# A change to a kernel

A Trainium2 kernel in raw Bass. Each change is traced through the code before it is run; then its result is given, and at the end why.

## The inputs

From the reference program:

~~~python
D_MODEL = 1024
BATCH = 1
SEQ = 256
DEPTH = 2
N_MIXERS = 2
N_RWKV_LAYERS = (DEPTH + 1) // 2
N_DSA_LAYERS = DEPTH // 2
N_META = 16
D_FF = 2816
NORM_EPS = 1e-6
HEAD_DIM = 64
ROPE_DIM = HEAD_DIM // 4
ROPE_THETA = 500000.0
RWKV_HEADS = D_MODEL // HEAD_DIM
D_DECAY_LORA = 64
D_AAA_LORA = 64
D_GATE_LORA = 160
RWKV_LN_EPS = 64e-5
ATT_HEADS = D_MODEL // HEAD_DIM
ATT_KV_HEADS = 4
ATT_GROUP = ATT_HEADS // ATT_KV_HEADS
IDX_HEADS = 8
IDX_DIM = 64
TOPK_MAX = 256
Q_BLOCK = 128
ATT_Q_W = ATT_HEADS * HEAD_DIM
ATT_KV_W = ATT_KV_HEADS * HEAD_DIM
IDX_Q_W = IDX_HEADS * IDX_DIM
ATT_SPLITS = (ATT_Q_W, ATT_Q_W + ATT_KV_W, ATT_Q_W + 2 * ATT_KV_W,
              ATT_Q_W + 2 * ATT_KV_W + IDX_Q_W, ATT_Q_W + 2 * ATT_KV_W + IDX_Q_W + IDX_DIM)
ATT_IN_W = ATT_Q_W + 2 * ATT_KV_W + IDX_Q_W + IDX_DIM + IDX_HEADS
DEPTH_2 = 1
HEAD_DIM_A = 64
N_HEADS_A = 8
WIDTH_A = N_HEADS_A * HEAD_DIM_A
DILATED_BRANCHES = ((128, 1), (512, 4), (2048, 16))
N_HEADS_B = 8
def setup_inputs(seed=0):
    out = dict(first_inputs(seed))
    for name, value in second_inputs(seed + 1).items():
        if name != "x":
            out[name + "_2"] = value
    return out
def setup_inputs(seed=0):
    import zlib
    import numpy as np
    out = dict(_drawn_inputs(seed))
    spreads = {}
    factors = {'rk_w1': 3.436,
     'rk_w2': 3.603,
     'rk_k_k': 3.227,
     'rk_lnx_g': 2.735,
     'at_q_g': 8.0,
     'at_k_g': 8.0,
     'norm_mix_g_2': 3.861,
     'qnorm_a_g_2': 8.0,
     'knorm_a_g_2': 7.873,
     'cq_norm_g_2': 8.0,
     'ckv_norm_g_2': 7.044,
     'qnorm_b_g_2': 8.0,
     'knorm_b_g_2': 8.0,
     'norm_ffn_g_2': 4.856}
    for name, (base, spread) in spreads.items():
        noise = np.random.default_rng([zlib.crc32(name.encode()), seed]).standard_normal(out[name].shape)
        drawn = base * np.exp(spread * noise) if base else spread * noise
        out[name] = __import__('jax').numpy.asarray(drawn.astype(out[name].dtype))
    for name, factor in factors.items():
        out[name] = (out[name] * factor).astype(out[name].dtype)
    return out
~~~

## The kernel

This version passes the check below. Parts that the changes do not touch are left out, as marked.

~~~python
import math
from contextlib import ExitStack, contextmanager
import numpy as np
import concourse.bass as bass
from concourse import mybir
F32 = mybir.dt.float32
F32R = mybir.dt.float32r
I32 = mybir.dt.int32
ALU = mybir.AluOpType
ACT = mybir.ActivationFunctionType
AX = mybir.AxisListType
D = 1024
KC = D // 128
META = 16
SEQ = 256
T = META + SEQ
FF = 2816
FC = FF // 128
# ... lines 19 to 29 left out
NEG = -1.0e30
CAP = 3.0e38
TAKEN = -3.4e38
STAGES = [
    ("f0_in", 22, 22, 2048), ("f0_dn", 16, 8, 1408),
    ("rk_k", 4, 4, 2048), ("lora_wa", 1, 1, 1024), ("rk_r", 4, 4, 2048), ("wa2", 1, 8, 1024),
    ("lora_g", 1, 1, 1280), ("rk_v", 4, 4, 2048),
    ("g2", 1, 4, 2048), ("rk_o", 4, 4, 2048),
    ("f1_in", 22, 22, 2048), ("f1_dn", 16, 8, 1408),
    ("f2_in", 22, 22, 2048), ("f2_dn", 16, 8, 1408),
    ("at_tail", 1, 1, 1024), ("at_qi", 2, 2, 2048), ("at_k", 1, 1, 2048), ("at_q", 4, 4, 2048),
# ... lines 41 to 47 stand in the diff
_u = _g = 0
for _name, _n, _m, _w in STAGES:
    U0[_name], G0[_name], UN[_name], GN[_name], UW[_name] = _u, _g, _n, _m, _w
    _u += _n
    _g += _m
UNITS = _u
RAW = 4
SPL = 2
def halves(w):
    cut = 1024 if w > 1024 else w // 2
    return (slice(0, cut), slice(cut, w))
# ... lines 59 to 71 left out
def shape_constants():
# ... lines 73 to 77 left out
    c["sel"] = np.zeros((128, 88), np.float32)
    c["sel"][np.arange(128), 30 + half] = 1.0
    for g, hd in enumerate(ROPE_ORDER):
        c["sel"][32 * g:32 * g + 32, 60 + hd] = 1.0
# ... lines 82 to 127 left out
    heads = np.repeat(np.arange(16), 64)
    rope = [4 * (g // 4) + ROPE_ORDER[g % 4] for g in np.repeat(np.arange(8), 32)]
    c["spread"] = (np.arange(16)[:, None] == np.concatenate([heads, rope])[None, :]).astype(np.float32)
# ... lines 131 to 143 left out
class Link:
# ... lines 145 to 157 left out
    def loop(self, times, per):
        first = self.n
        with self.eng.Fori(0, times) as i:
            self.i, self.per = i, per
            yield i
            assert self.n - first == per, f"steps {self.n - first}, not {per}"
# ... lines 164 to 178 left out
SPLITS = [("f0", 8), ("m0", 8), ("m1", 8), ("m2", 8), ("m3", 8), ("m4", 8), ("m5", 8), ("ro", 8),
          ("f1", 8), ("f2", 8), ("at", 8), ("f3", 8), ("b", 8), ("cq", 3), ("ckv", 1), ("ff", 8)]
X0, XM0 = {}, {}
_x = _m = 0
for _name, _n in SPLITS:
    X0[_name], XM0[_name] = _x, _m
    _x += _n
    _m += 0 if _name == "ro" else _n
NORMS = [(_name, 8) for _name in ("f0", "rk", "f1", "f2", "at", "f3", "b", "ff")]
# ... lines 188 to 192 left out
def build(nc, t):
    ctx = ExitStack()
    with ctx:
        used = [0]
        class Region:
            def __init__(self, start):
                self.here = start
            def __call__(self, name, shape, dtype=F32):
                size = 4 * int(np.prod(shape[1:]))
                x = nc.alloc_sbuf_tensor_at(name, shape, dtype, offset=self.here)
                self.here += (size + 31) // 32 * 32
                used[0] = max(used[0], self.here)
                return x
        def sem(name):
            return ctx.enter_context(nc.semaphore(name))
        keep = Region((nc.sbuf_base + 63) // 32 * 32)
        keep_at = keep.here
# ... lines 210 to 216 left out
        sel = keep("sel", [128, 88])
# ... lines 218 to 221 left out
        arena = keep.here
        xr = Region(arena)
# ... lines 224 to 226 left out
        after_x0 = xr.here
        xh[1] = xr("xh1", [128, KC, T], F32R)
        xl[1] = xr("xl1", [128, KC, T], F32R)
        after_x1 = xr.here
        ff = Region(after_x0)
        hid_h = ff("hid_h", [128, FC * T], F32R)
        hid_l = ff("hid_l", [128, FC * T], F32R)
        upg = ff("upg", [128, 2, T])
        sig = ff("sig", [128, 2, T])
        ff = Region(after_x0)
        hid2_h = ff("hid2_h", [128, 32 * SEQ], F32R)
        hid2_l = ff("hid2_l", [128, 32 * SEQ], F32R)
        act2 = ff("act2", [128, 2, 2, SEQ])
        hidf2 = ff("hidf2", [128, 2, 2, SEQ])
        outt = ff("outt", [128, KC, SEQ])
        rk = Region(after_x1)
        hn = rk("hn", [128, KC, T])
        xx = rk("xx", [128, KC, T])
        in_x2 = Region(rk.here)
        xh.append(in_x2("xh2", [128, KC, T], F32R))
        xl.append(in_x2("xl2", [128, KC, T], F32R))
        AR = Region(after_x0)("AR", [128, KC, NB, 2, BLK])
        after_ar = after_x0 + 4 * 2 * KC * TP
        r2 = Region(after_ar)
# ... lines 251 to 253 left out
        rk.here = gam_at = r2.here
        R_ = rk("R_", [128, KC, TP])
        A_ = rk("A_", [128, KC, TP])
        Gam = Region(gam_at)("Gam", [128, KC, NCH, HD])
        lh_at = rk.here
        lh = rk("lh", [128, T])
        lh_h = rk("lh_h", [128, T], F32R)
        lh_l = rk("lh_l", [128, T], F32R)
        gh = rk("gh", [80, 2, T])
        lh_end = rk.here
        gh_h = rk("gh_h", [128, 2, T], F32R)
        gh_l = rk("gh_l", [128, 2, T], F32R)
        wend = rk("wend", [128, KC, NCH])
        masks = rk("masks", [128, 7 * CH + 3 * BLK + HD])
        K_ = rk("K_", [128, KC, TP])
        bv_at = rk.here
        BV = rk("BV", [128, KC, 2, TP])
        B_, V_ = BV[:, :, 0, :], BV[:, :, 1, :]
        in_x3 = Region(bv_at)
        xh.append(in_x3("xh3", [128, KC, T], F32R))
        xl.append(in_x3("xl3", [128, KC, T], F32R))
        GG = Region(bv_at)("GG", [128, KC, NCH, HD])
        w_at = rk.here
        W_ = rk("W_", [128, KC, TP])
        bonus = Region(w_at)("bonus", [128, KC, T])
        early = Region(w_at)
# ... lines 280 to 282 left out
        assert w_at >= after_x0 + 4 * (2 * FC * T + 4 * T) and early.here <= rk.here
        in_x0 = Region(arena)
        in_x0("gn_squares", [128, KC, TP])
        kden = in_x0("kden", [128, T])
        knorm = Region(lh_at)("knorm", [128, T])
        at_top = Region(rk.here)
        wst = at_top("wst", [128, TP])
        lessk = at_top("lessk", [128, KC])
        tok4, kb, mrb, lt, uz, xt, xx3, lm, qq = [], [], [], [], [], [], [], [], []
        low_, mid, top, in_lh = Region(arena), Region(after_ar), Region(rk.here), Region(lh_at)
# ... lines 293 to 296 left out
        for p, (k_at, m_at, x_at, l_at) in enumerate(((low_,) * 4, (mid,) * 4, (mid,) * 4, (mid, in_lh, top, in_lh))):
            tok4.append(Region(four[p])(f"tok{p}", [BLK, 2, NB, 5, HD]))
            kb.append(k_at(f"kb{p}", [BLK, 2, NB, 2 * BLK]))
            mrb.append(m_at(f"mrb{p}", [BLK, 2, NB * BLK]))
            uz.append(Region(x_at.here)(f"uz{p}", [BLK, 2, NB, 2 * HD]))
# ... lines 302 to 307 left out
        in_low = Region(arena)
        S_ = [in_low(f"S{e}", [128, KC, HD]) for e in range(2)]
        assert low_.here <= after_x0 and mid.here <= gam_at and in_lh.here <= lh_end
        ds_ = Region(after_x1)
        rot_a = ds_("rot_a", [128, 128])
        cs_a = ds_("cs_a", [128, 2, T])
        cap = ds_("cap", [128, 2, T])
        qT = ds_("qT", [128, 8, SEQ])
        kT = ds_("kT", [128, 2, T])
        qiT = ds_("qiT", [128, 4, SEQ])
        kiT = ds_("kiT", [128, T])
        tailr = ds_("tailr", [128, T])
        vt = ds_("vt", [128, 3, 256])
        wit = ds_("wit", [128, 2, 8])
        rel = ds_("rel", [128, 2, 2, T])
        score = ds_("score", [128, 2, T])
        taken = [ds_(f"taken{i}", [128, 2, T]) for i in range(2)]
        m8 = ds_("m8", [128, 8])
        rcol_a = ds_("rcol_a", [128, 3, 4])
        sqk = ds_("sqk", [128, 2, T])
        sqq = ds_("sqq", [128, 8, SEQ])
        hinvk = ds_("hinvk", [128, T])
        hinvq = ds_("hinvq", [128, SEQ])
        rta = ds_("rta", [128, 2, T])
        lga = ds_("lga", [128, 2, 2, T])
        pra = ds_("pra", [128, 2, 2, T])
        prna = ds_("prna", [128, 2, 2, T])
        ptsa = ds_("ptsa", [128, 2, 2, 384])
        amin = ds_("amin", [128, 32])
        asuma = ds_("asuma", [128, 32])
        ainva = ds_("ainva", [128, 32])
        b2 = Region(after_x1)
        qka = b2("qka", [128, 8, SEQ])
        vat = b2("vat", [128, 2, 512])
        lath = b2("lath", [128, 8, SEQ], F32R)
        latl = b2("latl", [128, 8, SEQ], F32R)
        rings = b2.here
        craw = b2("craw", [128, 2, 2, SEQ])
        squares = Region(rings)("squares", [128, 8, SEQ])
        b2.here = rings + 4 * 8 * SEQ
        kr = b2("kr", [128, SEQ])
        kg = b2("kg", [128, SEQ])
        krs = b2("krs", [32, SEQ])
        lgb = Region(b2.here)("lgb", [128, 2, 2, SEQ])
        ksq = b2("ksq", [128, 4, SEQ])
        krot = b2("krot", [128, SEQ])
        qn = b2("qn", [128, 4, SEQ])
        qr = b2("qr", [128, 2, SEQ])
        qg = b2("qg", [128, 2, SEQ])
        kn = b2("kn", [128, 4, SEQ])
        krf = b2("krf", [128, 2, SEQ])
        vbt = b2("vbt", [128, 2, 512])
        hinva = b2("hinva", [16, SEQ])
        hinvb = b2("hinvb", [8, SEQ])
        prb = Region(b2.here)("prb", [128, 2, 2, SEQ])
        bt = [b2(f"bt{n}", [128, 2, SEQ]) for n in range(2)]
        cvr = b2("cvr", [128, SEQ])
        ccol = b2("ccol", [128, 2, 4])
        ccol2 = b2("ccol2", [128, 2, 4])
        fq = b2("fq", [128, 2, 8])
        fneg = b2("fneg", [128, 2, 8])
        gqk = b2("gqk", [128, 1])
        rcol_c = b2("rcol_c", [128, 2, 4])
        rcol_b = b2("rcol_b", [128, 2, 4])
        bmin = b2("bmin", [128, 32])
        bbias = b2("bbias", [128, 32])
        bsum = b2("bsum", [128, 32])
        binv = b2("binv", [128, 32])
        tb = Region(max(b2.here, after_x0 + 4 * (2 * FC * T + 12 * T)))
        bias = tb("bias", [128, 8, 256])
        causal = tb("causal", [128, 256])
        rot_b = tb("rot_b", [128, 128])
        cs_b = tb("cs_b", [128, 2, SEQ])
        posi = tb("posi", [128, SEQ], I32)
        posf = tb("posf", [128, SEQ])
        ang = tb("ang", [128, SEQ])
        red = tb("red", [128, SEQ])
        freq = tb("freq", [128, 2])
        spread = tb("spread", [16, 1280])
# ... lines 387 to 392 stand in the diff
        def by_head(tile, rows=16):
            return sel[:, 30 - 2 * tile:30 - 2 * tile + rows]
        def row(r, rows, m):
            return ident[0:rows, r:r + 1].broadcast_to([rows, m])
        s_raw = [sem(f"raw_arrived{i}") for i in range(RAW)]
        s_hi = sem("hi_split")
        s_lo = sem("lo_split")
        s_unit = sem("unit_used")
        s_free = sem("group_drained")
        s_xm = sem("x_made")
        s_xh = sem("x_high")
        s_x = sem("x_low")
# ... lines 405 to 466 left out
        b_sqk, b_sqq, b_sumk, b_sumq = sem("k_squared"), sem("q_squared"), sem("k_summed"), sem("q_summed")
        b_qg, b_rotd, b_f, b_om = (sem("q_rope_gain"), sem("rope_added"), sem("query_factor"),
# ... lines 469 to 495 left out
        def _(sp):
# ... lines 497 to 502 left out
            def load(name):
                src, w, u0 = t["w_" + name], UW[name], U0[name]
                def body(us, i):
                    for u in us:
                        U = u0 + u
                        arrived, split = val(16 * (U // RAW), i, 16), val(2 * (U - RAW + 1), i, 8)
                        s = src[u] if i is None else src[bass.ds(i * 4 + u, 1)].rearrange("o p w -> (o p) w")
# ... lines 510 to 620 left out
        def _(pe):
# ... lines 622 to 637 left out
            def project(name, n, b, x, norm=None, straight=0, wide=False, between=None):
                def first_two():
# ... lines 640 to 642 left out
                    for k in range(KC):
                        pe.wait_ge(s_x, X0[x] + k + 1)
# ... lines 645 to 651 left out
                def body(us, i):
                    for u in us:
# ... lines 654 to 660 left out
                        for mi in range(2):
# ... lines 662 to 664 left out
                            for k in range(KC):
                                if x and u == 0 and mi == 0:
                                    pe.wait_ge(s_x, X0[x] + k + 1)
# ... lines 668 to 712 left out
            norm_sum("rk", T)
# ... lines 714 to 718 left out
            for mi, b in ((0, 2), (1, 0)):
                for k in range(KC):
                    pe.wait_ge(s_x, X0[f"m{1 + mi}"] + k + 1)
# ... lines 722 to 739 left out
            pe.wait_ge(s_x, X0["m5"] + KC)
            pe.wait_ge(s_kksq, 1)
            for c in range(KC):
                last = mm(PS[0:16, 4, 0:T], by_head(c), ktmp[:, c, 0:T], start=c == 0, stop=c == KC - 1)
# ... lines 744 to 747 left out
            for mi in range(2):
                for k in range(KC):
                    pe.wait_ge(s_x, X0["m4"] + k + 1)
# ... lines 751 to 982 left out
            for c in range(KC):
                pe.wait_ge(s_ysq, c + 1)
                last = mm(PS[0:16, 6, 0:T], by_head(c), A_[:, c, 0:T], start=c == 0, stop=c == KC - 1)
# ... lines 986 to 1012 left out
            for k in range(KC):
                if k in (0, 4):
                    pe.wait_ge(s_lo, 2 * U + k // 4 + 1)
                pe.wait_ge(s_x, X0["at"] + k + 1)
# ... lines 1017 to 1051 left out
            def query_sum(u):
                pe.wait_ge(s_hsq, u + 2)
                for t_ in (2 * u, 2 * u + 1):
                    last = mm(PS[0:16, 6, 0:SEQ], by_head(t_), sqq[:, t_, :], start=t_ == 0, stop=t_ == 7)
# ... lines 1056 to 1089 left out
            for t_ in range(2):
                last = mm(PS[0:4, 4, 0:T], by_head(t_, 4), sqk[:, t_, :], start=t_ == 0, stop=t_ == 1)
# ... lines 1092 to 1218 left out
            def b_pairs(name, u, norm=None):
                U, G = U0[name] + u, G0[name] + u
                for mi in range(2):
                    pe.wait_ge(s_lo, 2 * U + mi + 1)
                    if mi == 0:
                        pe.wait_ge(s_free, G - 1)
                    for k in range(KC):
                        if norm and mi == 0:
                            pe.wait_ge(s_x, X0["b"] + k + 1)
                        c = mi * 1024 + k * 128
                        last = products(PS[:, G % 2, mi * SEQ:mi * SEQ + SEQ], weights(U, ALLR, slice(c, c + 128)),
                                        (xh[0][:, k, 0:SEQ], xl[0][:, k, 0:SEQ]), k == 0, k == KC - 1)
                    last.then_inc(s_unit, 1)
# ... lines 1232 to 1238 stand in the diff
                for k in range(4 * q, 4 * q + 4):
                    for j in range(2):
                        tb_ = slice(j * 128, j * 128 + 128)
                        last = products(PS[:, G % 2, j * 256:j * 256 + 256], weights(U, ALLR, slice(k * 256, k * 256 + 256)),
                                        (xh[0][:, k, tb_], xl[0][:, k, tb_]), k == 0 and j == 0, k == KC - 1, tokens=True,
                                        skip_group_check=True)
                last.then_inc(s_unit, 1)
            def b_queries(u, q):
                U, G = U0["b_uq"] + u, G0["b_uq"] + u
                pe.wait_ge(s_lo, 2 * U + q + 1)
                if q == 0:
                    pe.wait_ge(s_free, G - 1)
                for k in range(4 * q, (4, 6)[q]):
                    for mi in range(2):
                        c = k * 256 + mi * 128
                        last = products(PS[:, G % 2, mi * SEQ:mi * SEQ + SEQ], weights(U, ALLR, slice(c, c + 128)),
                                        (lath[:, k, :], latl[:, k, :]), k == 0 and mi == 0, k == 5, skip_group_check=True)
                last.then_inc(s_unit, 1)
            def b_keys(g):
                U, G = U0["b_ukv"], G0["b_ukv"] + g
# ... lines 1259 to 1265 left out
            def b_latent_values(j):
                U, G = U0["b_ukv"], G0["b_ukv"] + 2 + j
                pe.wait_ge(s_free, G - 1)
                tb_ = slice(j * 128, j * 128 + 128)
                for k in range(2):
                    c = k * 1024 + 512
                    last = products(PS[:, G % 2, 0:512], weights(U, ALLR, slice(c, c + 512)),
                                    (lath[:, 6 + k, tb_], latl[:, 6 + k, tb_]), k == 0, k == 1, tokens=True)
# ... lines 1274 to 1288 left out
            def scores(J):
                p_, b = J % 8 // 2, J % 2
                nk = 128 * (b + 1)
                tb_ = slice(128 * b, 128 * b + 128)
                for e in range(2):
                    if J:
                        pe.wait_ge(s_lg, 2 * J - 1 + e)
                    r = slice(64 * e, 64 * e + 64)
                    if J < 8:
                        mm(PS[:, 4 + e, 0:nk], qka[r, p_, tb_], qka[r, 4 + p_, 0:nk], start=True, stop=True).then_inc(s_lgm, 1)
                    else:
                        mm(PS[:, 4 + e, 0:nk], qn[r, p_, tb_], kn[r, p_, 0:nk], start=True, stop=False)
                if J >= 8:
                    for e in range(2):
                        r = slice(64 * e + 32 * (p_ % 2), 64 * e + 32 * (p_ % 2) + 32)
                        mm(PS[:, 4 + e, 0:nk], qr[r, p_ // 2, tb_], krf[r, p_ // 2, 0:nk], start=False, stop=True).then_inc(s_lgm, 1)
            def transposes(J):
                pe.wait_ge(s_prn, 2 * J + 2)
                if J:
                    pe.wait_ge(s_pte, J)
                for e in range(2):
                    for n in range(J % 2 + 1):
                        last = nc.tensor.transpose(PS[:, 6, e * 256 + n * 128:e * 256 + n * 128 + 128],
                                                   prnb[:, J % 2, e, n * 128:n * 128 + 128], ident[:, :])
                last.then_inc(s_ptm, 1)
            def values(J):
                pe.wait_ge(s_pte, J + 1)
                if J:
                    pe.wait_ge(s_ol, J)
                p_, b, v_ = J % 8 // 2, J % 2, vat if J < 8 else vbt
                for n in range(b + 1):
                    for e in range(2):
                        g = 64 * (2 * p_ + e)
                        last = mm(PS[64 * e:64 * e + 64, 7, 0:128], v_[:, n, g:g + 64],
                                  ptb[:, J % 2, e, n * 128:n * 128 + 128], start=n == 0, stop=n == b)
                last.then_inc(s_om, 1)
            def attend(J):
                if J + 1 < 16:
                    scores(J + 1)
                if 0 <= J - 1 < 16:
# ... lines 1329 to 1334 stand in the diff
            U, G = U0["b_tail"], G0["b_tail"]
            pe.wait_ge(s_lo, 2 * U + 2)
            pe.wait_ge(s_free, G - 1)
            for k in range(KC):
                last = products(PS[:, G % 2, 0:SEQ], weights(U, ALLR, slice(k * 128, k * 128 + 128)),
                                (xh[0][:, k, 0:SEQ], xl[0][:, k, 0:SEQ]), k == 0, k == KC - 1)
            last.then_inc(s_unit, 2)
            for j in range(2):
                last = mm(PS[:, 7, 4 * j:4 * j + 4], rstd[:, j * 128:j * 128 + 128], ident[:, 0:4],
                          start=True, stop=True)
# ... lines 1345 to 1366 left out
            U = U0["b_ukv"]
            pe.wait_ge(s_lo, 2 * U + 2)
            pe.wait_ge(s_x, X0["ckv"] + 1)
            b_keys(0)
            b_keys(1)
            for j in range(8):
                if j % 2 == 0:
                    pe.wait_ge(s_hsq, AT5 + j // 2 + 1)
                last = mm(PS[0:16, 2, 0:SEQ], by_head(j), squares[:, j, :], start=j == 0, stop=j == 7)
# ... lines 1376 to 1378 left out
            pe.wait_ge(b_rotd, 1)
            pe.wait_ge(b_sqk, 1)
            mm(PS[0:8, 3, 0:SEQ], ones[0:32, 0:8], krs[:, :], start=True, stop=False)
            for j in range(4):
                if j % 2 == 0:
                    pe.wait_ge(b_sqk, 2 + j // 2)
                last = mm(PS[0:8, 3, 0:SEQ], by_head(j, 8), ksq[:, j, :], start=False, stop=j == 3)
            last.then_inc(b_sumk, 1)
            b_values(0, 0)
# ... lines 1388 to 1394 left out
            b_values(0, 1)
            pe.wait_ge(s_hinv, AT2 + 2)
            for q in range(2):
                last = mm(PS[:, 2, q * SEQ:q * SEQ + SEQ], spread_rope(q), hinvb[:, :], start=True, stop=True)
            last.then_inc(s_hb, 1)
            for n in range(2):
                if n:
                    pe.wait_ge(s_hsc, AT5 + 5)
                for q in range(2):
                    last = mm(PS[:, 3 - n, q * SEQ:q * SEQ + SEQ], spread_two(8, 2 * n + q), hinvb[:, :], start=True, stop=True)
# ... lines 1405 to 1445 stand in the diff
            attend(9)
            b_output(0, 0, (2,))
            b_output(0, 1, (2,))
            attend(10)
            attend(11)
            b_output(0, 0, (3,)).then_inc(s_unit, 1)
            b_output(0, 1, (3,)).then_inc(s_unit, 2)
            attend(12)
            attend(13)
            b_output(1, 0, (0,))
            b_output(1, 1, (0,))
            attend(14)
            attend(15)
            b_output(1, 0, (1,)).then_inc(s_unit, 1)
            b_output(1, 1, (1,))
            attend(16)
            values(15)
# ... lines 1463 to 1470 left out
            project("b_ff1", SEQ, 0, "ff", norm="ff", straight=4)
# ... lines 1472 to 1479 left out
        def _(dve):
# ... lines 1481 to 1524 left out
            def swiglu(f):
# ... lines 1526 to 1542 left out
                def third(u, i):
                    dve.wait_ge(s_hhi, val(hb + u + 1, i, 4))
                    o = slice(u * T, u * T + n) if i is None else bass.ds(i * (4 * T) + u * T, n)
# ... lines 1546 to 1561 left out
            def residual(name, n, w, units, factor, norm, g, split, last=False):
                per = 8 if w == 2 else 2
                def chunk(m, i):
                    return hv(n, m)[:, 0, :] if i is None else h[:, bass.ds(i * per + m, 1), T - n:T].rearrange("p o n -> p (o n)")
                def add(m, i):
# ... lines 1567 to 1588 left out
                    if m >= 2:
                        dve.wait_ge(s_x, val(X0[split] + m - 1, i, per))
                    gm = col(g + m) if i is None else vec[:, bass.ds(i * per + (g + m), 1)]
                    v.tensor_scalar(xg(m, n), x, gm, None, ALU.mult).then_inc(s_xm, 1)
                def after_act(m, i):
                    if g is not None:
                        dve.wait_ge(s_xh, val(X0[split] + m + 1, i, per))
                        o = slice(m, m + 1) if i is None else bass.ds(i * per + m, 1)
                        low(xl[0][:, o, 0:n].rearrange("p o n -> p (o n)"), xg(m, n),
                            xh[0][:, o, 0:n].rearrange("p o n -> p (o n)"), s_x)
# ... lines 1599 to 1608 left out
            def split_input(name, b, made, n, chunks=range(KC), at0=0):
                for k in chunks:
                    dve.wait_ge(s_xh, X0[name] + k - at0 + 1)
                    low(xl[b][:, k, 0:n], made(k), xh[b][:, k, 0:n], s_x)
# ... lines 1613 to 1640 left out
            for m in range(KC + 1):
                if m in (0, 4):
                    dve.wait_ge(s_h[m // 4], 16)
                if m < KC:
                    if m >= 2:
                        dve.wait_ge(s_x, m - 1)
                    v.tensor_scalar(xg(m, T), h[:, m, :], col(gain["f0"] + m), None, ALU.mult).then_inc(s_xm, 1)
                if m:
# ... lines 1649 to 1651 left out
                    low(xl[0][:, m - 1, :], xg(m - 1, T), xh[0][:, m - 1, :], s_x)
            swiglu("f0")
            residual("f0_dn", T, 1, 2, 0.5, "rk", None, None)
            dve.wait_ge(s_ssa, 8 * N0["rk"] + 8)
            rms("rk", T)
# ... lines 1657 to 1665 left out
            def mix(s, half):
# ... lines 1667 to 1671 left out
                for c in range(4 * half, 4 * half + 4):
                    n = X0[f"m{s}"] + c
                    if n >= X0["m0"] + 4:
                        dve.wait_ge(s_x, n - 3)
                    v.scalar_tensor_tensor(mixed_chunk(c), xx[:, c, :], col(VEC["rk_mix"] + 8 * which + c), hn[:, c, :],
                                           ALU.mult, ALU.add).then_inc(s_xm, 1)
                for c in range(4 * half, 4 * half + 4):
                    dve.wait_ge(s_xh, X0[f"m{s}"] + c + 1)
                    low(xl[b][:, c, :], mixed_chunk(c), xh[b][:, c, :], s_x)
# ... lines 1681 to 1947 left out
            norms, values = bank(G0["at_o"]), bank(G0["at_o"] + 1)
# ... lines 1949 to 1980 left out
            for j in range(19):
# ... lines 1982 to 1985 left out
                if 0 <= j - 3 < 16:
# ... lines 1987 to 1989 left out
                    low(xl[1][:, c // 2, o], PS[:, values + c % 2, 0:128], xh[1][:, c // 2, o], a_ol)
# ... lines 1991 to 2001 left out
            def latent_low(g):
                dve.wait_ge(s_xh, X0["cq"] + g + 1)
                low(latl[:, 2 * g:2 * g + 2, :], scaled_latent(g), lath[:, 2 * g:2 * g + 2, :], s_x)
            for u in range(4):
# ... lines 2006 to 2010 left out
                if u >= 2:
                    dve.wait_ge(s_xh, X0["cq"] + u - 1)
# ... lines 2013 to 2045 left out
            v.tensor_tensor(krot[:, :], krot[:, :], PS[:, 3, 0:SEQ], ALU.add).then_inc(b_rotd, 1)
            drain_normed("b_ka", 1, qka[:, 6:8, :])
            dve.wait_ge(s_cinv, 1)
            for g in range(2):
                dve.wait_ge(s_part, 11 + g)
                v.tensor_tensor(kn[:, 2 * g:2 * g + 2, :], chunk_pair(G0["b_ukv"] + g),
# ... lines 2052 to 2057 left out
            for j in range(2):
                G = G0["b_ukv"] + 2 + j
                dve.wait_ge(*((s_unit, 2 * (U0["b_ukv"] + 1)) if j else (s_part, 13)))
                v.tensor_scalar(vbt[:, j, :], PS[:, G % 2, 0:512], rcol_c[:, j, 0:1], None, ALU.mult).then_inc(s_free, 1)
            dve.wait_ge(s_hroot, AT2 + 1)
            v.reciprocal(hinva[:, :], hinva[:, :]).then_inc(s_hinv, 1)
            dve.wait_ge(b_sumk, 1)
            v.tensor_scalar(hinvb[:, :], PS[0:8, 3, 0:SEQ], 1 / 96, EPS, ALU.mult, ALU.add).then_inc(s_hvar, 1)
            dve.wait_ge(s_hroot, AT2 + 2)
            v.reciprocal(hinvb[:, :], hinvb[:, :]).then_inc(s_hinv, 1)
            def spread_pair(n):
                return PS[:, n, :].rearrange("p (q n) -> p q n", q=2)
            for n, (j, g) in enumerate(((0, "qa_g"), (4, "ka_g"), (2, "qa_g"), (6, "ka_g"))):
                dve.wait_ge(s_hb, AT5 + n + 1)
# ... lines 2072 to 2078 stand in the diff
                                          rcol_b[:, j, 0:1], None, ALU.mult)
                    ins.then_inc(s_free if j else s_dve, 1)
                step.n += 1
            values_drain(0)
            dve.wait_ge(s_hb, AT5 + 5)
            dve.wait_ge(b_rotd, 1)
            v.tensor_tensor(krf[:, :, :], krot[:, :].unsqueeze(1).broadcast_to([128, 2, SEQ]), spread_pair(2),
                            ALU.mult).then_inc(s_hsc, 1)
            for n in range(2):
                dve.wait_ge(s_hb, AT5 + 6 + n)
                x = kn[:, 2 * n:2 * n + 2, :]
# ... lines 2090 to 2106 left out
            def query_factor():
                dve.wait_ge(b_sumq, 1)
# ... lines 2109 to 2116 left out
            def probabilities(J):
# ... lines 2118 to 2120 left out
                if J >= 2:
                    dve.wait_ge(s_ptm, J - 1)
                for e in range(2):
                    c = 2 * J + e
                    v.tensor_scalar(prnb[:, J % 2, e, 0:nk], prb[:, J % 2, e, 0:nk], binv[:, c:c + 1], None,
                                    ALU.mult).then_inc(s_prn, 1)
            def queries_drain(u, dst):
                U, G = U0["b_uq"] + u, G0["b_uq"] + u
                dve.wait_ge(s_unit, 2 * (U + 1))
                v.tensor_copy(dst, chunk_pair(G)).then_inc(s_free, 1)
            dve.wait_ge(s_bld, 128)
# ... lines 2132 to 2143 stand in the diff
                    c = J - 3
# ... lines 2145 to 2166 stand in the diff
                def tail(u):
                    dve.wait_ge(s_hf2, val(u + 1, i, 4))
                    o = slice(2 * u * SEQ, 2 * u * SEQ + 2 * SEQ) if i is None else bass.ds(i * (8 * SEQ) + 2 * u * SEQ, 2 * SEQ)
                    low(hid2_l[:, o], hidf2[:, u % 2, :, :].rearrange("p m n -> p (m n)"), hid2_h[:, o], s_hlo2)
                for k, u in enumerate(us):
                    U, G = U0["b_ff1"] + u, G0["b_ff1"] + u
                    dve.wait_ge(s_unit, val(2 * (U + 1), i, 8))
                    if u == 0:
                        rms("ff", SEQ)
                    v.scalar_tensor_tensor(act2[:, u % 2, :, :], PS[:, bank(G):bank(G) + 2, 0:SEQ], 0.0,
                                           rstd[:, 0:SEQ].unsqueeze(1).broadcast_to([128, 2, SEQ]),
# ... lines 2178 to 2189 left out
        def _(act):
# ... lines 2191 to 2195 left out
            def hi(U, i=None, k=4, w=None, only=(0, 1)):
                if U >= UNITS:
                    return
                w = widths[U] if w is None else w
                act.wait_ge(s_raw[U % RAW], val(16 * (U // RAW + 1), i, 4 * k))
                for q, part in enumerate(halves(w)):
                    if q not in only:
                        continue
                    if U >= SPL:
                        act.wait_ge(s_unit, val(2 * (U - SPL) + q + 1, i, 2 * k))
                    f(whi[U % SPL][:, part], raw[U % RAW][:, part], ACT.Copy).then_inc(s_hi, 1)
# ... lines 2207 to 2216 left out
            def swiglu_in(fn):
                n, name, hb = tok[fn], fn + "_in", HB[fn]
                def high(u, i):
                    act.wait_ge(s_hid, val(hb + u + 1, i, 4))
                    o = slice(u * T, u * T + n) if i is None else bass.ds(i * (4 * T) + u * T, n)
# ... lines 2222 to 2236 left out
            def residual(name, n, w, units, norm, split, done=0):
                per = 4 if w == 2 else 2
                def after_add(j, i):
                    for m in range(j * w, j * w + w):
                        x = hv(n, m)[:, 0, :] if i is None else h[:, bass.ds(i * per + m, 1), T - n:T].rearrange("p o n -> p (o n)")
                        if split:
                            act.wait_ge(s_xm, val(XM0[split] + m + 1, i, per))
                            o = slice(m, m + 1) if i is None else bass.ds(i * per + m, 1)
# ... lines 2245 to 2268 left out
            for dst, name in ((ones, "ones"), (ident, "ident"), (bo64, "bo64"), (sel, "sel")):
# ... lines 2270 to 2286 left out
            residual("f0_dn", T, 1, 2, "rk", None)
            root("rk", T)
# ... lines 2289 to 2480 left out
            values = bank(G0["at_o"] + 1)
            for j in range(19):
# ... lines 2483 to 2489 left out
                if 0 <= j - 3 < 16:
                    c = j - 3
                    act.wait_ge(a_om, c + 1)
                    f(xh[1][:, c // 2, 128 * (c % 2):128 * (c % 2) + 128], PS[:, values + c % 2, 0:128],
# ... lines 2494 to 2509 left out
            def latent(g):
# ... lines 2511 to 2514 left out
                act.wait_ge(s_xm, XM0["cq"] + g + 1)
                f(lath[:, 2 * g:2 * g + 2, :], scaled_latent(g), ACT.Copy).then_inc(s_xh, 1)
            def heads_square(name, u, j):
                act.wait_ge(s_free, G0[name] + u + 1)
                f(squares[:, j:j + 2, :], qka[:, j:j + 2, :], ACT.Square).then_inc(s_hsq, 1)
# ... lines 2520 to 2536 left out
            act.wait_ge(s_cv, 1)
            f(cvr[:, :], cvr[:, :], ACT.Sqrt).then_inc(s_cst, 1)
            hi(U0["b_ka"] + 1)
            heads_square("b_qa", 1, 2)
            hi(U0["b_ukv"])
            heads_square("b_ka", 0, 4)
            hi(U0["b_va"])
            heads_square("b_ka", 1, 6)
            for g in range(2):
                act.wait_ge(s_free, G0["b_ukv"] + g + 1)
# ... lines 2547 to 2556 stand in the diff
            for J in range(19):
                if 0 <= J - 2 < 16:
                    c = J - 2
                    w = 128 * (c % 2 + 1)
                    act.wait_ge(s_ptm, c + 1)
                    if c >= 2:
                        act.wait_ge(s_om, c - 1)
                    f(ptb[:, c % 2, :, 0:w], PS[:, 6, :].rearrange("p (e x) -> p e x", e=2)[:, :, 0:w], ACT.Copy).then_inc(s_pte, 1)
                if 0 <= J - 3 < 16:
# ... lines 2566 to 2572 stand in the diff
                    nk = 128 * (J % 2 + 1)
                    for e in range(2):
                        c = 2 * J + e
                        if J < 8:
                            act.wait_ge(s_lg, c + 1)
                        else:
                            act.wait_ge(b_lb, J - 7)
                        if J >= 2:
                            act.wait_ge(s_prn, c - 3)
                        hd = 2 * (J % 8 // 2) + e
                        f(prb[:, J % 2, e, 0:nk], lgb[:, J % 2, e, 0:nk], ACT.Exp,
# ... lines 2584 to 2601 stand in the diff
                    hi(U0["b_o"] + 2, only=(1,))
                    hi(U0["b_o"] + 3)
            hi(U0["b_ff1"])
            residual("b_o", SEQ, 2, 1, "ff", "ff", done=4)
            def ff1(us, i):
                for u in us:
                    hi(U0["b_ff1"] + u + 1, i, 4, 2048)
                    if u == 0:
                        root("ff", SEQ)
                    act.wait_ge(s_free, val(G0["b_ff1"] + u + 1, i, 4))
                    step.do(f(hidf2[:, u % 2, :, :], act2[:, u % 2, :, :], ACT.Square))
                    o = slice(2 * u * SEQ, 2 * u * SEQ + 2 * SEQ) if i is None else bass.ds(i * (8 * SEQ) + 2 * u * SEQ, 2 * SEQ)
# ... lines 2614 to 2619 left out
def tiles(w, cols):
    k, n = w.shape[0] // 128, w.shape[1] // cols
    return np.ascontiguousarray(w.reshape(k, 128, n, cols).transpose(2, 1, 0, 3)).reshape(n, 128, k * cols)
def pairs(w):
    n = w.shape[1] // 256
    x = w.reshape(KC, 128, n, 2, 128).transpose(2, 1, 3, 0, 4)
    return np.ascontiguousarray(x).reshape(n, 128, 2048)
# ... lines 2627 to 2632 left out
def layout(inp):
# ... lines 2634 to 2637 left out
    for i in range(4):
        w = f["ffn_w_in"][i // 2, i % 2]
        w = w.reshape(D, 2, FC, 128).transpose(0, 2, 1, 3).reshape(D, 2 * FF)
        out[f"w_f{i}_in"] = pairs(w)
        out[f"w_f{i}_dn"] = down_units(f["ffn_w_out"][i // 2, i % 2], 2)
    for name in "rkvo":
        out["w_rk_" + name] = pairs(f["rk_w_" + name][0])
    out["w_lora_wa"] = tiles(np.concatenate([f["rk_w1"][0], f["rk_a1"][0]], 1), 128)
    out["w_lora_g"] = tiles(f["rk_g1"][0], 160)
    out["w_wa2"] = np.concatenate([f["rk_w2"][0], f["rk_a2"][0]], 0)[None]
    g2 = np.zeros((1, 128, 2, D), np.float32)
    g2[0, 0:80] = f["rk_g2"][0].reshape(2, 80, D).transpose(1, 0, 2)
    out["w_g2"] = g2.reshape(1, 128, 2 * D)
    w = f["at_w_in"][0]
    head = [8 * (j // 4) + 4 * e + j % 4 for j in range(8) for e in range(2)]
    by_pair = (64 * np.array(head)[:, None] + np.arange(64)[None, :]).reshape(-1)
    out["w_at_q"] = pairs(w[:, 0:1024][:, by_pair])
    out["w_at_k"] = pairs(w[:, 1024:1280])
    out["w_at_v"] = tiles(w[:, 1280:1536], 256)
    out["w_at_qi"] = pairs(w[:, 1536:2048])
    out["w_at_tail"] = tiles(np.concatenate([w[:, 2048:2120], np.zeros((D, 56), np.float32)], 1), 128)
# ... lines 2659 to 2665 stand in the diff
    rope = [4 * (j // 4) + ROPE_ORDER[j % 4] for j in range(8)]
    out["w_b_uq"] = tiles(np.concatenate([uq[:, rope, 64:96].reshape(768, 256), uq[:, :, 0:64].reshape(768, 512)], 1), 256)
    kv = f["w_ukv_2"].reshape(256, 8, 128)
    out["w_b_ukv"] = tiles(np.concatenate([kv[:, :, 0:64].reshape(256, 512), kv[:, :, 64:].reshape(256, 512)], 1), 1024)
    out["w_b_o"] = np.ascontiguousarray(f["w_o_2"].reshape(2, 4, 128, 2, 512).transpose(0, 3, 2, 1, 4)).reshape(4, 128, 2048)
    out["w_b_ff1"] = pairs(f["w_ff1_2"])
    out["w_b_ff2"] = down_units(f["w_ff2_2"], 2)
    vecs = [f["norm_g"], f["rk_mix"], f["rk_w0"], f["rk_a0"], f["rk_k_k"], f["rk_k_a"], f["rk_r_k"],
            f["rk_lnx_g"], f["rk_lnx_b"], f["norm_mix_g_2"], f["norm_ffn_g_2"], f["cq_norm_g_2"], f["ckv_norm_g_2"]]
    vecs += [np.concatenate([f[n].reshape(-1)] * 2) for n in ("at_q_g", "at_k_g", "qnorm_a_g_2", "knorm_a_g_2")]
    for n in ("qnorm_b_g_2", "knorm_b_g_2"):
# ... lines 2677 to 2699 left out
~~~

## The check

Each version is built for the chip and then run in the instruction-level simulator with its race detector on. The run must end, and the outputs must be finite and agree with the reference within bounds. A version can fail by a data race, a semaphore race, a deadlock, NaN or inf, wrong values, a read of memory that it has not written, or a refusal by the build. The simulator fills memory that was never written with NaN and refuses most reads of bytes that still belong to an earlier tile.

## Change 1, to the kernel above

~~~diff
--- before.py
+++ after.py
@@ -41,7 +41,7 @@
     ("at_v", 1, 1, 2048), ("at_o", 4, 4, 2048),
     ("f3_in", 22, 22, 2048), ("f3_dn", 16, 8, 1408),
     ("b_cq", 3, 3, 2048), ("b_ckv", 1, 1, 2048), ("b_tail", 1, 1, 1024), ("b_qa", 2, 2, 2048), ("b_ka", 2, 2, 2048),
-    ("b_ukv", 1, 4, 2048), ("b_va", 2, 2, 2048), ("b_uq", 3, 3, 1536),
+    ("b_ukv", 1, 4, 2048), ("b_va", 1, 1, 2048), ("b_uq", 3, 3, 1536), ("b_vb", 1, 1, 2048),
     ("b_o", 4, 4, 2048), ("b_ff1", 16, 16, 2048), ("b_ff2", 16, 8, 2048),
 ]
 U0, G0, UN, GN, UW = {}, {}, {}, {}, {}
@@ -387,6 +387,7 @@
         an = Region(arena)
         prnb = an("prnb", [128, 2, 2, SEQ])
         ptb = an("ptb", [128, 2, 2, SEQ])
+        print("USED", used[0], "END", nc.sbuf_usable_end, "tb", tb.here, "b2", b2.here, "rk", rk.here, at_top.here, "ds", ds_.here, "ff", ff.here, "x0", after_x0, "arena", arena)
         assert an.here <= after_x0
         assert used[0] <= nc.sbuf_usable_end, (used[0], nc.sbuf_usable_end)
         PS = ctx.enter_context(nc.psum_tensor("PS", [128, 8, 512], F32))
@@ -1232,7 +1233,8 @@
                     if norm and mi == 0:
                         norm_sum(norm, SEQ)
             def b_values(u, q):
-                U, G = U0["b_va"] + u, G0["b_va"] + u
+                name = ("b_va", "b_vb")[u]
+                U, G = U0[name], G0[name]
                 pe.wait_ge(s_lo, 2 * U + q + 1)
                 if q == 0:
                     pe.wait_ge(s_free, G - 1)
@@ -1329,6 +1331,14 @@
                     transposes(J - 1)
                 if 0 <= J - 2 < 16:
                     values(J - 2)
+            def query_sums():
+                pe.wait_ge(b_sqq, 3)
+                for j in range(2):
+                    tb_ = slice(j * 128, j * 128 + 128)
+                    for q in range(6):
+                        heads = by_head(q - 2, 8) if q >= 2 else sel[:, 60 - 4 * q:68 - 4 * q]
+                        last = mm(PS[:, 3, 8 * j:8 * j + 8], squares[:, q, tb_], heads, start=q == 0, stop=q == 5)
+                last.then_inc(b_sumq, 1)
             for u in range(3):
                 b_pairs("b_cq", u, norm="b" if u == 0 else None)
             b_pairs("b_ckv", 0)
@@ -1405,41 +1415,36 @@
                 last.then_inc(s_hb, 1)
             pe.wait_ge(s_hsc, AT5 + 2)
             scores(0)
-            b_values(1, 0)
+            pe.wait_ge(s_x, X0["cq"] + 3)
+            b_queries(0, 0)
             attend(0)
-            b_values(1, 1)
+            b_queries(0, 1)
             pe.wait_ge(s_hsc, AT5 + 4)
             attend(1)
-            pe.wait_ge(s_x, X0["cq"] + 3)
-            b_queries(0, 0)
+            b_queries(1, 0)
             attend(2)
-            b_queries(0, 1)
-            attend(3)
-            b_queries(1, 0)
-            attend(4)
             b_queries(1, 1)
             pe.wait_ge(b_qg, 1)
             pe.wait_ge(s_hsc, AT5 + 7)
             for q in range(2):
                 last = mm(PS[:, 2, q * SEQ:q * SEQ + SEQ], rot_b[:, :], qg[:, q, :], start=True, stop=True)
             last.then_inc(s_hrot, 1)
+            attend(3)
+            b_queries(2, 0)
+            attend(4)
+            b_queries(2, 1)
             attend(5)
-            b_queries(2, 0)
-            attend(6)
-            b_queries(2, 1)
-            transposes(6)
-            values(5)
+            b_values(1, 0)
+            query_sums()
+            b_values(1, 1)
+            scores(7)
+            transposes(5)
+            pe.wait_ge(s_free, G0["b_vb"] + 1)
+            values(4)
+            pe.wait_ge(b_rotd, 2)
+            attend(7)
             pe.wait_ge(s_free, G0["b_o"])
             b_output(0, 0, (0, 1)).then_inc(s_unit, 1)
-            pe.wait_ge(b_sqq, 3)
-            for j in range(2):
-                tb_ = slice(j * 128, j * 128 + 128)
-                for q in range(6):
-                    heads = by_head(q - 2, 8) if q >= 2 else sel[:, 60 - 4 * q:68 - 4 * q]
-                    last = mm(PS[:, 3, 8 * j:8 * j + 8], squares[:, q, tb_], heads, start=q == 0, stop=q == 5)
-            last.then_inc(b_sumq, 1)
-            pe.wait_ge(b_rotd, 2)
-            scores(8)
             attend(8)
             pe.wait_ge(b_f, 1)
             b_output(0, 1, (0, 1))
@@ -2072,7 +2077,8 @@
                 x = qka[:, j:j + 2, :]
                 v.scalar_tensor_tensor(x, x, col(VEC[g]), spread_pair(4 + n), ALU.mult, ALU.mult).then_inc(s_hsc, 1)
             def values_drain(u):
-                U, G = U0["b_va"] + u, G0["b_va"] + u
+                name = ("b_va", "b_vb")[u]
+                U, G = U0[name], G0[name]
                 dve.wait_ge(s_unit, 2 * (U + 1))
                 for j in range(2):
                     ins = v.tensor_scalar(vat[:, j, u * 256:u * 256 + 256], PS[:, G % 2, j * 256:j * 256 + 256],
@@ -2132,12 +2138,10 @@
             for J in range(19):
                 if J < 16:
                     logits(J)
-                if J == 8:
+                if J == 7:
                     query_factor()
                 if 8 <= J < 16:
                     exponent_bias(J)
-                if J == 1:
-                    values_drain(1)
                 if 0 <= J - 1 < 16:
                     probabilities(J - 1)
                 if 0 <= J - 3 < 16:
@@ -2145,22 +2149,24 @@
                     dve.wait_ge(s_oh, c + 1)
                     o = slice(128 * (c % 2), 128 * (c % 2) + 128)
                     low(xl[1][:, c // 2, o], PS[:, 7, 0:128], xh[1][:, c // 2, o], s_ol)
-                if J == 3:
+                if J == 1:
                     G = G0["b_uq"]
                     dve.wait_ge(s_unit, 2 * (U0["b_uq"] + 1))
                     v.tensor_scalar(qg[:, :, :], chunk_pair(G), col(VEC["qb_r"]), None, ALU.mult).then_inc(b_qg, 1)
                     queries_drain(0, qr[:, :, :])
-                if J == 5:
+                if J == 3:
                     queries_drain(1, qn[:, 0:2, :])
-                if J == 6:
+                if J == 4:
                     cos, sin = (cs_b[:, n, :].unsqueeze(1).broadcast_to([128, 2, SEQ]) for n in range(2))
                     dve.wait_ge(s_hrot, AT5 + 2)
                     step.do(v.tensor_tensor(spread_pair(2), spread_pair(2), sin, ALU.mult))
                     dve.wait_ge(b_sqq, 1)
                     step(v.tensor_tensor(qr[:, :, :], qg[:, :, :], cos, ALU.mult))
                     v.tensor_tensor(qr[:, :, :], qr[:, :, :], spread_pair(2), ALU.add).then_inc(b_rotd, 1)
-                if J == 7:
+                if J == 5:
                     queries_drain(2, qn[:, 2:4, :])
+                if J == 6:
+                    values_drain(1)
             residual("b_o", SEQ, 2, 1, 1.0, "ff", VEC["norm_ffn"], "ff", last=True)
             def ff1(us, i):
                 us = list(us)
@@ -2547,10 +2553,10 @@
                 f(ksq[:, 2 * g:2 * g + 2, :], kn[:, 2 * g:2 * g + 2, :], ACT.Square).then_inc(b_sqk, 1)
             act.wait_ge(s_hvar, AT2 + 1)
             f(hinva[:, :], hinva[:, :], ACT.Sqrt).then_inc(s_hroot, 1)
-            hi(U0["b_va"] + 1)
+            hi(U0["b_uq"])
             act.wait_ge(s_hvar, AT2 + 2)
             f(hinvb[:, :], hinvb[:, :], ACT.Sqrt).then_inc(s_hroot, 1)
-            hi(U0["b_uq"])
+            hi(U0["b_uq"] + 1)
             def queries_square(u, dst, src):
                 act.wait_ge(s_free, G0["b_uq"] + u + 1)
                 f(dst, src, ACT.Square).then_inc(b_sqq, 1)
@@ -2566,7 +2572,7 @@
                     c = J - 3
                     act.wait_ge(s_om, c + 1)
                     f(xh[1][:, c // 2, 128 * (c % 2):128 * (c % 2) + 128], PS[:, 7, 0:128], ACT.Copy).then_inc(s_oh, 1)
-                if J == 8:
+                if J == 7:
                     act.wait_ge(s_hvar, AT2 + 3)
                     f(fq[:, :, :], fq[:, :, :], ACT.Sqrt).then_inc(s_hroot, 1)
                 if J < 16:
@@ -2584,18 +2590,19 @@
                           bias=bmin[:, c:c + 1] if J < 8 else bbias[:, c:c + 1],
                           scale=-1.0 if J < 8 else fneg[:, J % 2, hd:hd + 1], accum_out=bsum[:, c:c + 1]).then_inc(s_ex, 1)
                 if J == 1:
-                    hi(U0["b_uq"] + 1)
+                    hi(U0["b_uq"] + 2)
+                if J == 2:
+                    queries_square(0, squares[:, 0:2, :], qr[:, :, :])
                 if J == 3:
-                    hi(U0["b_uq"] + 2)
+                    hi(U0["b_vb"])
                 if J == 4:
-                    queries_square(0, squares[:, 0:2, :], qr[:, :, :])
+                    queries_square(1, squares[:, 2:4, :], qn[:, 0:2, :])
                 if J == 5:
                     hi(U0["b_o"])
                 if J == 6:
-                    queries_square(1, squares[:, 2:4, :], qn[:, 0:2, :])
+                    queries_square(2, squares[:, 4:6, :], qn[:, 2:4, :])
                 if J == 7:
                     hi(U0["b_o"] + 1)
-                    queries_square(2, squares[:, 4:6, :], qn[:, 2:4, :])
                 if J == 9:
                     hi(U0["b_o"] + 2, only=(0,))
                 if J == 12:
@@ -2659,7 +2666,8 @@
     out["w_at_o"] = pairs(f["at_w_o"][0][by_pair])
     w = f["w_in_2"]
     out["w_b_qa"], out["w_b_ka"] = pairs(w[:, 0:512]), pairs(w[:, 512:1024])
-    out["w_b_va"], out["w_b_cq"] = tiles(w[:, 1024:1536], 256), pairs(w[:, 1536:2304])
+    out["w_b_va"], out["w_b_vb"] = tiles(w[:, 1024:1280], 256), tiles(w[:, 1280:1536], 256)
+    out["w_b_cq"] = pairs(w[:, 1536:2304])
     out["w_b_ckv"] = pairs(w[:, 2304:2560])
     out["w_b_tail"] = tiles(np.concatenate([w[:, 2560:2592]] * 4, 1), 128)
     uq = f["w_uq_2"].reshape(768, 8, 96)
~~~

### Trace

1. The hunks, in the diff's order.
   - `STAGES`: `b_va` shrinks to one unit and one group, and `b_vb` (1, 1, 2048) is inserted after `b_uq`.
   - A `print` of region ends is added.
   - `b_values` takes U and G from `b_va` or `b_vb`.
   - A PE helper `query_sums` is added (PS bank 3, `squares`, `b_sqq`, `b_sumq`).
   - PE main order: the queries move forward, and `b_values(1, ·)` moves from around `attend(0)` to after `attend(5)`. `attend(6)` is written out as `scores(7)`, `transposes(5)`, `values(4)`.
   - `values_drain` gets the new names. In the DVE loop, `query_factor` goes J 8→7, `values_drain(1)` goes J 1→6, and the query drains and rope move two trips earlier.
   - ACT: the `hi` calls are renamed, the squares move to J 2, 4, 6, and the sqrt of `fq` moves to J 7.
   - `layout`: `w_b_va` is cut in two as `w_b_va` and `w_b_vb`.

2. Numbering. Summing `STAGES` gives U0: `b_ukv` 194, `b_va` 195, `b_uq` 196, `b_vb` 199, `b_o` 200. G0: `b_ukv` 172, `b_va` 176, `b_uq` 177, `b_vb` 180, `b_o` 181. Totals are unchanged, so `b_o` and later stages keep their numbers. `tiles(w[:, 1024:1280], 256)` gives one 2048-wide unit, as does its twin, so shapes agree. The loader and low-split lists are left out; nothing is concluded from them.

3. Are `hi` calls still in unit order? ACT now splits 196 and 197 before the loop, 198 at J=1, 199 at J=3, 200 at J=5 and 201 at J=7. The old names produced the same numbers at the same places. PE uses 195, 196, 197, 198, 199, 200 in that order, so `s_unit` counts match.

4. Could the trips lock up? At J=1, `hi(198)` needs unit 196, used by `b_queries(0, 1)` before `attend(1)`; `scores(1)` was issued in `attend(0)`. At J=3, `hi(199)` needs unit 197, used right after `attend(2)`, which issued `scores(3)`. At J=5, `hi(200)` needs unit 198, used after `attend(4)`. At J=6, `query_sums` needs `b_sqq` 3, set after exp(6), whose `scores(6)` came in `attend(5)`. DVE J=6 then waits `s_unit` 400 from `b_values(1, 1)`, and `probabilities(5)` is already issued. PE's `transposes(5)` needs `s_prn` 12 and `s_pte` 5, and both exist. No cycle appears.

5. Does the J=7 factor chain close? ACT's sqrt at J=7 stands behind `s_ptm` 6 and `s_om` 5. `transposes(5)` and `values(4)` supply them, with `s_free` 181 coming from DVE J=6. DVE's `probabilities(6)` follows the factor, and `transposes(6)` in `attend(7)` waits for it. This closes as far as printed.

6. PSUM groups. Banks are G % 2: queries use 1, 0, 1 and `b_vb` uses 0. `b_values(1, 0)` waits `s_free` ≥ 179, which `queries_drain(1, ...)` at J=3 supplies for group 178, the last user of bank 0. Bank 3 was released before `s_hsc` AT5+7, which PE waits for ahead of the rotation. No bank conflict follows here.

7. Operands of the early queries. `lath` needs `s_x` at X0["cq"]+3, and PE already waited for X0["ckv"]+1, a higher count. `qr` is overwritten at J=4 only behind `b_sqq` 1, after ACT's square at J=2. `vat` columns 256 to 511 are first read by `values(4)`, behind `s_free` 181. These close.

8. Operands of the late `b_values(1, ·)`. It reads `xh[0][:, k, tb_]` and `xl[0][:, k, tb_]`. Are those bytes still intact after `attend(5)`? The split buffers come from `xr = Region(arena)` and end at `after_x0`. One [128, 8, 272] tensor takes 8 × 272 × 4 = 8704 bytes per partition. `an = Region(arena)` places `prnb` at arena+0 to 4096 and `ptb` at 4096 to 8192, and asserts `an.here <= after_x0`. The three lines that follow it are left out, but whichever of `xh[0]` or `xl[0]` stands first is covered by these 8192 bytes but for its last 512, and `products` reads both.

9. What protected this before? The old DVE J=1 trip ran `values_drain(1)` before `probabilities(0)`. The drain waits for both halves of the second value unit, so the last attention-phase read of the split input was complete before the first write to `prnb`. ACT's `ptb` writes follow the transposes, hence that same point. Moving the drain to J=6 takes this wait away, and nothing printed replaces it.

10. The new order by hand. DVE's `probabilities(0)` at J=1 writes `prnb[:, 0]`; `values_drain(0)` orders it only against `b_values(0, ·)`. By `attend(5)`, probabilities 0 to 4 and transposed copies have overwritten the input. `b_values(1, 0)` reads chunks k=0..3 with row starts 0, 1088, 2176 and 3264, up to byte 4288. Concurrently, DVE J=6 issues `probabilities(5)` into `prnb[:, 1]`, bytes 2048 to 4096, after `s_ptm` ≥ 4, `logits(6)` and exp(5).

11. Does anything order that pair? PE first waits for `s_prn` 12 in `transposes(5)`, which stands after `b_values(1, 1)`. DVE waits for no completion of `b_values(1, 0)` before `probabilities(5)`. ACT's `ptb` copy for c=4 starts at byte 4096, and chunk 3 reaches byte 4288; PE meets its `s_pte` 5 only later, though `b_sqq` 3 orders it before the second half. The overlap between the write and PE's read is unordered. The Trainium skill's architecture page says engines run in parallel and synchronize only through semaphores, so queue position gives no cover across DVE and PE.

12. Weighing. The second half of `vat` would also be computed from attention probabilities instead of the normalized input, so wrong values are certain on every schedule if the run reached the comparison. The race detector meets the unordered write and read during the run, before any comparison. Deadlock and a refused build find no support in the printed lines. The forecast is a data race on the `prnb`/`ptb` bytes over the first split buffer.

Verdict before the run: it fails with a data race (chance of passing: 4 in 100).

### Result

The version read memory that it had not written, or went out of bounds.

~~~text
RuntimeError: Attempt to read data for sbuf tensor xh0_66 (id: 23) accessed memory that's potentially conflicting with
  - prnb_228 (line 202, 
~~~

## Trying a fix

Steps 8 to 10 of the trace found this: the message's `xh0_66` is the first split buffer `xh[0]`, and `prnb_228` is `prnb` laid over it from `arena`. The message is cut after "line 202"; its refused read is what step 10 expected of the late `b_values(1, ...)`.

~~~diff
--- before.py
+++ after.py
@@ -379,4 +379,5 @@
         rot_b = tb("rot_b", [128, 128])
         cs_b = tb("cs_b", [128, 2, SEQ])
+        an_at = tb.here
         posi = tb("posi", [128, SEQ], I32)
         posf = tb("posf", [128, SEQ])
@@ -385,9 +386,9 @@
         freq = tb("freq", [128, 2])
         spread = tb("spread", [16, 1280])
-        an = Region(arena)
+        an = Region(an_at)
         prnb = an("prnb", [128, 2, 2, SEQ])
         ptb = an("ptb", [128, 2, 2, SEQ])
         print("USED", used[0], "END", nc.sbuf_usable_end, "tb", tb.here, "b2", b2.here, "rk", rk.here, at_top.here, "ds", ds_.here, "ff", ff.here, "x0", after_x0, "arena", arena)
-        assert an.here <= after_x0
+        assert an.here <= tb.here
         assert used[0] <= nc.sbuf_usable_end, (used[0], nc.sbuf_usable_end)
         PS = ctx.enter_context(nc.psum_tensor("PS", [128, 8, 512], F32))
~~~

`prnb` takes the 4096 bytes of `posi`, `posf`, `ang`, `red`; `ptb` takes `freq` and 4064 of the 5120 bytes of `spread`. The space total stays, and `xh[0]` and `xl[0]` survive. PE's printed `spread` helpers precede `scores(0)`, which both writers follow. That the angle scratch is dead once `cs_b` serves the key rope is likely but rests on left-out lines. A second fault in the reordered groups is the other risk. Chance of passing: 80 in 100.

The patched version passed the check.

The pass confirms that the late `b_values(1, ...)` can read its split input once `prnb` and `ptb` lie elsewhere; the patched version was not run on a chip. The patch cures the fault, adds no wait and gives up no part of the change. That `posi`, `posf`, `ang`, `red` and `freq` are dead by then, and that no left-out line reads `spread` later, was guessed at left-out lines; the simulator accepts it. No other printed place needs mending.

## Why change 1 failed

The rule comes from the check's text: the simulator refuses most reads of bytes that still belong to an earlier tile. Here an overwrite is ordered before the read: `transposes(4)` in `attend(5)` waits for `s_prn` 10, so probabilities 0 to 4 are written before `b_values(1, 0)` begins. In the passing kernel `values_drain(1)` at DVE trip J=1, with its wait for both halves, stood before `probabilities(0)`. A chip would be harmed too: by the code, half of `vat` would come from a partly overwritten input. The chip was not run.

The trace in hindsight. Steps 8 to 10 reached the cause. Step 12 went wrong: "The race detector meets the unordered write and read during the run, before any comparison." It weighed the race only against the final comparison and left out the check that refuses a read of another tile's bytes.

Step 10 already had the deciding fact: probabilities 0 to 4 had overwritten the input before `b_values(1, 0)`. The first chunk, k=0, starts on bytes of `prnb[:, 0]`, while the unordered `probabilities(5)` writes only bytes 2048 to 4096. So, by the code, the certain fault comes at the first chunk and the race at later ones.

The race of step 11 is real by the printed waits, but no run shows it. The wrong values of step 12 follow from the code, also not run, but "instead of the normalized input" overstates them: the 8192 bytes cover only one of the two split buffers, and not all of it, so the input is corrupted in part. The patched version has neither, since the buffers no longer overlap.

To carry over. When a change delays a read past writes to a buffer laid over the same bytes, check which tile wrote the bytes last, in the order in which they are read: most reads behind an ordered overwrite are refused as another tile's memory on every schedule, and where such a read comes first it stops the run before a race on later bytes.
